# A change to a kernel

A Trainium2 kernel in raw Bass. Each change is traced through the code before it is run; then its result is given, and at the end why.

## The inputs

From the reference program:

~~~python
D_MODEL = 1024
BATCH = 1
SEQ = 1024
DEPTH = 1
GRID_W = 64
CTX_LEN = 256
HEAD_DIM = 64
DIFF_HEADS = 4
DIFF_V_DIM = 2 * HEAD_DIM
GQA_HEADS = 8
GQA_KV_HEADS = 2
MIX_WIDTH = DIFF_HEADS * DIFF_V_DIM + GQA_HEADS * HEAD_DIM
IN_SIZES = (DIFF_HEADS * 2 * HEAD_DIM, DIFF_HEADS * 2 * HEAD_DIM, DIFF_HEADS * DIFF_V_DIM,
            GQA_HEADS * HEAD_DIM, GQA_KV_HEADS * HEAD_DIM, GQA_KV_HEADS * HEAD_DIM)
IN_WIDTH = sum(IN_SIZES)
ROPE_THETA = 10000.0
Q_BLOCK = 128
N_EXPERTS = 64
N_GROUPS = 8
TOPK_GROUPS = 4
TOP_K = 8
EXPERT_DIM = 256
SHARED_DIM = 256
ROUTED_SCALE = 2.5
EXPERT_BLOCK = 256
N_MOD = 6
EPS = 1e-6
kernel_name = "hybrid_diffattn_gqa_moe_dit_block"
_drawn_inputs = setup_inputs
def setup_inputs(seed: int = 0) -> dict:
    key = jax.random.key(seed)
    ks = jax.random.split(key, 32)
    f32 = jnp.float32
    def nrm(k, shape, scale):
        return jax.random.normal(k, shape, f32) * scale
    def gain(k, shape):
        return 1.0 + 0.1 * jax.random.normal(k, shape, f32)
    L, D = DEPTH, D_MODEL
    return {
        "x": nrm(ks[0], (BATCH, SEQ, D), 1.0),
        "c": nrm(ks[1], (BATCH, D), 1.0),
        "ctx": nrm(ks[2], (BATCH, CTX_LEN, D), 1.0),
        "c_ctx": nrm(ks[3], (D,), 1.0),
        "w_mod": nrm(ks[4], (L, D, N_MOD * D), D ** -0.5),
        "b_mod": nrm(ks[5], (L, N_MOD * D), 0.02),
        "g_pre_mix": gain(ks[6], (L, D)),
        "g_post_mix": gain(ks[7], (L, D)),
        "w_in": nrm(ks[8], (L, D, IN_WIDTH), D ** -0.5),
        "q_norm_g": gain(ks[9], (L, HEAD_DIM)),
        "k_norm_g": gain(ks[10], (L, HEAD_DIM)),
        "lambda_q1": nrm(ks[11], (L, HEAD_DIM), 0.1),
        "lambda_k1": nrm(ks[12], (L, HEAD_DIM), 0.1),
        "lambda_q2": nrm(ks[13], (L, HEAD_DIM), 0.1),
        "lambda_k2": nrm(ks[14], (L, HEAD_DIM), 0.1),
        "subln_g": gain(ks[15], (L, DIFF_V_DIM)),
        "w_out": nrm(ks[16], (L, MIX_WIDTH, D), MIX_WIDTH ** -0.5),
        "g_pre_ffn": gain(ks[17], (L, D)),
        "g_post_ffn": gain(ks[18], (L, D)),
        "w_router": nrm(ks[19], (L, D, N_EXPERTS), D ** -0.5),
        "router_bias": nrm(ks[20], (L, N_EXPERTS), 0.01),
        "w_exp_gate": nrm(ks[21], (L, N_EXPERTS, D, EXPERT_DIM), D ** -0.5),
        "w_exp_up": nrm(ks[22], (L, N_EXPERTS, D, EXPERT_DIM), D ** -0.5),
        "w_exp_down": nrm(ks[23], (L, N_EXPERTS, EXPERT_DIM, D), EXPERT_DIM ** -0.5),
        "w_sh_gate": nrm(ks[24], (L, D, SHARED_DIM), D ** -0.5),
        "w_sh_up": nrm(ks[25], (L, D, SHARED_DIM), D ** -0.5),
        "w_sh_down": nrm(ks[26], (L, SHARED_DIM, D), SHARED_DIM ** -0.5),
    }
def setup_inputs(seed=0):
    import zlib
    import numpy as np
    out = dict(_drawn_inputs(seed))
    spreads = {}
    factors = {}
    for name, (base, spread) in spreads.items():
        noise = np.random.default_rng([zlib.crc32(name.encode()), seed]).standard_normal(out[name].shape)
        drawn = base * np.exp(spread * noise) if base else spread * noise
        out[name] = __import__('jax').numpy.asarray(drawn.astype(out[name].dtype))
    for name, factor in factors.items():
        out[name] = (out[name] * factor).astype(out[name].dtype)
    return out
~~~

## The kernel

This version passes the check below. Parts that the changes do not touch are left out, as marked.

~~~python
import math
from contextlib import ExitStack
import numpy as np
import concourse.bass as bass
from concourse import mybir
F32 = mybir.dt.float32
BF16 = mybir.dt.bfloat16
I32 = mybir.dt.int32
U32 = mybir.dt.uint32
ALU = mybir.AluOpType
ACT = mybir.ActivationFunctionType
AX = mybir.AxisListType
P = 128
D = 1024
KD = D // P
SEQ, CTX = 1024, 256
# ... lines 17 to 19 left out
HD = 64
DH, GH, GKV = 4, 8, 2
NP = 8
NH = 2 * NP
# ... lines 24 to 27 left out
E, FE = 64, 256
NG, TOPG, TOPK = 8, 4, 8
# ... lines 30 to 35 left out
NBLK = SEQ * TOPK // P + E
WS = 4
NPC = 6
SCALE = HD ** -0.5
# ... lines 40 to 42 left out
    def sb(self, st, name, shape, dt=F32):
        return st.enter_context(self.nc.sbuf_tensor(name, shape, dt))
    def pb(self, st, name, shape, dt=F32):
        return st.enter_context(self.nc.psum_tensor(name, shape, dt))
    def sem(self, st, name):
        return st.enter_context(self.nc.semaphore(name))
def chain(eng, s, start=0):
    n = [0]
    def step(ins):
        n[0] += 1
        ins.then_inc(s, 1)
        eng.wait_ge(s, start + n[0])
    step.n = n
    return step
A1, B1, A1C, B1C, A2, B2, G1, G2 = range(8)
def modulation(b, a, ident, rows, nlam, mhalf, w_in, s_win):
    nc = b.nc
    SL, SW = 2, 512
    NS = 6 * D // SW
    with ExitStack() as ph:
# ... lines 63 to 93 left out
        def _(sp):
# ... lines 95 to 99 left out
            with sp.Fori(1, NS // SL) as i:
                for u in range(SL):
                    sp.wait_ge(s_prod, i * SL + (u - SL + 1))
                    sp.dma_start(ring[:, u], wm[:, :, ds(i * (SL * SW) + u * SW, SW)]).then_inc(s_slab[u], 16)
            sp.dma_start(w_in[:], a["w_in"][0].rearrange("(k p) n -> p k n", p=P)).then_inc(s_win, 16)
        @block.scalar
        def _(act):
            act.dma_start(ident[:], a["k_ident"]).then_inc(s_small, 16)
            act.dma_start(sel[:], a["k_select"]).then_inc(s_small, 16)
            act.dma_start(brow[:], a["b_mod"].broadcast_to([2, 6 * D])).then_inc(s_small, 16)
            for j, g in enumerate(("g_pre_mix", "g_post_mix", "g_pre_ffn", "g_post_ffn")):
                act.dma_start(grow[:, j], a[g].broadcast_to([2, D])).then_inc(s_small, 16)
# ... lines 112 to 114 left out
            act.activation(sg[:], cs[:], ACT.Exp, scale=-1.0).then_inc(s_exp, 1)
            act.wait_ge(s_lam, 1)
            act.activation(lamt[:, 2:4], lamt[:, 0:2], ACT.Exp).then_inc(s_exp, 1)
            for n in range(1, 16, 2):
                act.wait_ge(s_bc, n + 1)
                r, h = divmod(n, 2)
                act.activation(rows[:, r, h * 512:(h + 1) * 512], ps[:, n % 8], ACT.Copy).then_inc(s_out, 1)
        @block.vector
        def _(dve):
# ... lines 124 to 132 left out
            nc.vector.tensor_reduce(lamt[:, 0:2], lamj[:], AX.X, ALU.add).then_inc(s_lam, 1)
# ... lines 134 to 137 left out
            with dve.Fori(0, NS // SL) as i:
                for u in range(SL):
                    dve.wait_ge(s_prod, i * SL + u + 1)
                    at = i * (SL * SW) + u * SW
                    nc.vector.tensor_tensor(mflat[:, ds(at, SW)], ps[0:2, u], brow[:, ds(at, SW)], ALU.add).then_inc(s_row, 1)
# ... lines 143 to 173 left out
def projections(b, a, ident, rows, mhalf, w_in, s_win, kT, vv, qT_d):
    nc = b.nc
    TURNS = KT_N // 2
    with ExitStack() as ph:
# ... lines 178 to 217 left out
        def _(sp):
# ... lines 219 to 223 left out
            def turn(i, last):
                if not last:
                    for u in range(2):
                        sp.wait_ge(s_T, i * NGR + (HG[u] + 2))
                        sp.dma_start(xt[u][:], xa[ds(i * (2 * P) + (2 + u) * P, P), :]).then_inc(s_x[u], 16)
                for u in range(2):
                    if not last:
                        sp.wait_ge(s_rope, i * 2 + (u + 1))
                        sp.dma_start(rt[u][:], rope[ds(i * (2 * P) + (2 + u) * P, P)]).then_inc(s_rt[u], 16)
# ... lines 233 to 240 left out
        def _(act):
            def square(i, u):
# ... lines 243 to 245 left out
                act.activation(junk[:], xt[u][:], ACT.Square, scale=D ** -0.5, accum_out=ssq[:, u, 0:1]).then_inc(s_sq, 1)
            def out_h(i, u):
                for g in range(2):
                    act.wait_ge(s_T, i * NGR + (HG[u] + g + 1))
                    act.activation(hT[u][:, 4 * g:4 * g + 4], psT[:, (HG[u] + g) % 3].rearrange("p (k n) -> p k n", k=4),
                                   ACT.Copy).then_inc(s_Te, 1)
# ... lines 252 to 268 left out
            def out_qk(i, u):
                for g, (cols, kind, at) in enumerate(QKG):
# ... lines 271 to 280 left out
                    act.activation(dst, src, ACT.Copy).then_inc(s_Te, 1)
            def turn(i, last):
# ... lines 283 to 301 left out
        def _(pool):
            def rstd_h(i, u, own):
                pool.wait_ge(s_sq, i * 2 + (u + 1))
                nc.gpsimd.tensor_tensor(ssq[:, u, 1:2], ssq[:, u, 0:1], mhalf[:, 16:17], ALU.add).then_inc(s_pool, 1)
                pool.wait_ge(s_pool, own)
                nc.gpsimd.tensor_tensor(ssq[:, u, 1:2], ssq[:, u, 1:2], mhalf[:, 0:1], ALU.pow).then_inc(s_rh, 1)
            def rstd_heads(i, u, own):
                pool.wait_ge(s_hv, i * 2 + (u + 1))
                nc.gpsimd.tensor_tensor(hss[:, 16:26], hss[:, 0:10], mhalf[:, 16:26], ALU.add).then_inc(s_pool, 1)
                pool.wait_ge(s_pool, own)
                nc.gpsimd.tensor_tensor(hss[:, 16:26], hss[:, 16:26], mhalf[:, 0:10], ALU.pow).then_inc(s_rr, 1)
            def turn(i, last):
# ... lines 314 to 324 left out
        def _(dve):
            STEPS = 2 * (1 + 6 + 1)
            def make_h(step, u, i):
# ... lines 328 to 331 left out
                nc.vector.tensor_tensor(xt[u][:], xt[u][:], rows[:, rb], ALU.add).then_inc(s_h, 1)
            def rotary(step, u, i):
# ... lines 334 to 361 left out
                nc.vector.tensor_tensor(t1[:], t1[:], t2[:], ALU.add).then_inc(s_rope, 1)
            def turn(i, last, base):
# ... lines 364 to 379 left out
        def _(pe):
# ... lines 381 to 410 left out
            def turn(i):
# ... lines 412 to 420 left out
def attention(b, a, ident, nlam, mhalf, kT, vv, qT_d, o_d):
    nc = b.nc
    CW = [(0, 512), (512, 512), (1024, 256)]
    with ExitStack() as ph:
# ... lines 425 to 470 left out
        def _(pool):
            pool.sem_inc(s_obfree, 1)
            with pool.Fori(0, NT) as i:
# ... lines 474 to 478 left out
                pool.sem_inc(s_carry, 1)
                pool.dma_start(o_d[ds(i * P, P), :], ob[:]).then_inc(s_od, 16)
                pool.wait_ge(s_od, i * 16 + 16)
                pool.sem_inc(s_obfree, 1)
        @block.scalar
        def _(act):
            act.sem_inc(s_exp, 3)
            with act.Fori(0, NT) as i:
                def exps(k):
                    act.wait_ge(s_nb, i * NH + (k + 1))
                    for j, (o, w) in enumerate(CW):
                        act.activation(pr[:, k % 2, o:o + w], psS[:, j, 0:w], ACT.Exp, bias=nb[:, k % 4:k % 4 + 1],
                                       scale=SCALE, accum_out=sm[:, k % 4, j:j + 1]).then_inc(s_exp, 1)
                exps(0)
                for k in range(NH):
                    for j in (0, 2):
                        o, w = CW[j]
                        act.wait_ge(s_tp, i * C3 + (3 * k + j + 1))
                        act.activation(pT[:, k % 2, o // P:(o + w) // P], psP[:, j, 0:w].rearrange("p (t n) -> p t n", n=P),
                                       ACT.Copy).then_inc(s_pta, 1)
# ... lines 499 to 501 left out
        def _(dve):
            dve.sem_inc(s_of, 2)
            dve.wait_ge(s_g, 16)
            first = chain(dve, s_dve)
            first(nc.vector.tensor_scalar_mul(sg[:], sg[:], 1.0 - LAM_INIT))
            STEPS = NH * 3 + DH * (2 + 3) + GH * 2
            with dve.Fori(0, NT) as i:
# ... lines 509 to 518 left out
                def finish(k):
# ... lines 520 to 527 left out
                    elif p < DH:
                        step(nc.vector.tensor_tensor(rs[:, 2:3], r, nlam[:], ALU.mult))
                        dve.wait_ge(s_of, i * NH + (k + 2))
                        nc.vector.scalar_tensor_tensor(o2[:], psO[:, k % 2, 0:DIFF_V], rs[:, 2:3], o1[:], ALU.mult, ALU.add).then_inc(s_of, 1)
                        dve.wait_ge(s_of, i * NH + (k + 3))
                        nc.vector.tensor_tensor_reduce(out=oj[:], in0=o2[:], in1=o2[:], scale=1.0 / DIFF_V, scalar=EPS,
                                                       op0=ALU.mult, op1=ALU.add, accum_out=rs[:, 3:4]).then_inc(s_ov, 1)
# ... lines 535 to 537 left out
                    else:
                        j = p - DH
                        at = 512 + (j + 4 * h) * HD
                        nc.vector.tensor_scalar_mul(ob[:, at:at + HD], psO[:, k % 2, 0:HD], r).then_inc(s_of, 1)
# ... lines 542 to 588 left out
def output_and_router(b, a, ident, rows, mhalf, x1, entry, mask, o_d, h2_d, y_d):
    nc = b.nc
    TURNS = NT // 2
    with ExitStack() as ph:
# ... lines 593 to 604 left out
        yb = [b.sb(ph, f"y_shared{u}", [P, D]) for u in range(2)]
        aT = b.sb(ph, "act_T", [P, 2, P])
# ... lines 607 to 615 left out
        psY = b.pb(ph, "ps_y", [P, 4, 512])
        psR = b.pb(ph, "ps_r", [P, 512])
        psG = b.pb(ph, "ps_g", [P, 512])
        S = {n: b.sem(ph, "r_" + n) for n in (
            "weights", "T", "Te", "proj", "sqP", "rs1", "x1", "sqX", "rs2", "h2", "logit", "expR", "gu", "expG",
            "act", "down", "yout", "routed", "h2_stored", "y_stored", "dve", "pool", "hold", "carry")}
# ... lines 622 to 628 left out
        def _(sp):
# ... lines 630 to 632 left out
            with sp.Fori(0, TURNS - 1) as i:
                for u in range(2):
                    sp.wait_ge(S["T"], i * GR + (GO[u] + 2))
                    sp.dma_start(ot[u][:], o_d[ds(i * (2 * P) + (2 + u) * P, P), :]).then_inc(s_o[u], 16)
                    sp.wait_ge(S["x1"], i * 2 + (u + 1))
                    sp.dma_start(xr[u][:], a["tokens"][ds(i * (2 * P) + (CTX + (2 + u) * P), P), :]).then_inc(s_xr[u], 16)
        @block.gpsimd
        def _(pool):
            with pool.Fori(0, TURNS) as i:
                for u in range(2):
                    m = ms[:, u]
                    pool.wait_ge(S["sqP"], i * 4 + (2 * u + 2))
                    nc.gpsimd.tensor_tensor(m[:, 2:3], m[:, 0:1], m[:, 1:2], ALU.add).then_inc(S["pool"], 1)
                    pool.wait_ge(S["pool"], i * 6 + (3 * u + 1))
                    nc.gpsimd.tensor_tensor(m[:, 3:4], m[:, 2:3], mhalf[:, 16:17], ALU.add).then_inc(S["pool"], 1)
# ... lines 648 to 650 left out
                    nc.gpsimd.tensor_tensor(m[:, 6:7], m[:, 5:6], mhalf[:, 16:17], ALU.add).then_inc(S["pool"], 1)
# ... lines 652 to 654 left out
                    pool.sem_inc(S["carry"], 1)
                    pool.dma_start(h2_d[ds(i * (2 * P) + u * P, P), :], h2[u][:]).then_inc(S["h2_stored"], 16)
                for u in range(2):
                    pool.wait_ge(S["yout"], i * 2 + (u + 3))
                    pool.sem_inc(S["carry"], 1)
                    pool.dma_start(y_d[ds(i * (2 * P) + u * P, P), :], yb[u][:]).then_inc(S["y_stored"], 16)
                pool.wait_ge(S["h2_stored"], i * 32 + 32)
                pool.wait_ge(S["y_stored"], i * 32 + 32)
                pool.sem_inc(S["hold"], 1)
        @block.scalar
        def _(act):
# ... lines 666 to 670 left out
            act.dma_start(bias[:], a["router_bias"].broadcast_to([P, E])).then_inc(S["weights"], 16)
            act.sem_inc(S["Te"], 2)
            act.sem_inc(S["yout"], 2)
            act.sem_inc(S["expR"], 1)
            with act.Fori(0, TURNS) as i:
                def out_T(dst, n, w=4):
                    act.wait_ge(S["T"], i * GR + (n + 1))
                    act.activation(dst, psT[:, n % 2, 0:w * P].rearrange("p (k n) -> p k n", n=P), ACT.Copy).then_inc(S["Te"], 1)
                def squares(u):
# ... lines 680 to 685 left out
                    act.activation(junk[:], x1[:, ds(i * 2 + u, 1)].rearrange("p o n -> p (o n)"), ACT.Square,
                                   scale=D ** -0.5, accum_out=ms[:, u, 5:6]).then_inc(S["sqX"], 1)
                    act.wait_ge(S["sqX"], i * 2 + (u + 1))
                def exps(u):
                    act.wait_ge(S["logit"], i * 2 + (u + 1))
                    act.activation(sc[:, u], psR[:, 0:E], ACT.Exp, scale=-1.0).then_inc(S["expR"], 1)
                    act.wait_ge(S["gu"], i * 2 + (u + 1))
                    act.activation(ga[u][:], psG[:, 0:FE], ACT.Exp, scale=-1.0).then_inc(S["expG"], 1)
                def y_out(u):
                    for h in range(2):
                        act.wait_ge(S["down"], i * 4 + (2 * u + h + 1))
# ... lines 697 to 709 left out
                for u in range(2):
                    out_T(aT[:], GA[u], 2)
# ... lines 712 to 715 left out
        def _(dve):
            STEPS = 2 * (2 + 3 + 23)
            dve.sem_inc(S["hold"], 1)
            dve.sem_inc(S["act"], 1)
            dve.wait_ge(S["weights"], NW * 16)
            with dve.Fori(0, TURNS) as i:
                step = chain(dve, S["dve"], i * STEPS)
                def residual(u):
                    X = x1[:, ds(i * 2 + u, 1)].rearrange("p o n -> p (o n)")
                    dve.wait_ge(s_xr[u], i * 16 + 16)
                    dve.wait_ge(S["rs1"], i * 2 + (u + 1))
                    Y = psY[:, 2 * u:2 * u + 2].rearrange("p b n -> p (b n)")
                    step(nc.vector.scalar_tensor_tensor(tmp[:], Y, ms[:, u, 4:5], rows[:, G1], ALU.mult, ALU.mult))
                    nc.vector.tensor_tensor(X, tmp[:], xr[u][:], ALU.add).then_inc(S["x1"], 1)
# ... lines 730 to 734 left out
                    nc.vector.tensor_tensor(h2[u][:].rearrange("p (k q) -> p q k", k=KD), tmp[:].rearrange("p (q k) -> p q k", k=KD),
                                            rows[:, B2].rearrange("p (q k) -> p q k", k=KD), ALU.add).then_inc(S["h2"], 1)
# ... lines 737 to 742 left out
                def route(u):
                    def steph(ins):
                        step(ins)
                        dve.sem_inc(S["carry"], 1)
# ... lines 747 to 750 left out
                    steph(nc.vector.tensor_tensor(sel, s, bias[:], ALU.add))
# ... lines 752 to 754 left out
                    steph(nc.vector.tensor_tensor(r8[:, 0], g8[:, :, 0], g8[:, :, 1], ALU.add))
# ... lines 756 to 759 left out
                    step(nc.vector.tensor_scalar(r8[:, 4], r8[:, 3], -1.0, BIG, ALU.add, ALU.mult))
# ... lines 761 to 764 left out
                    steph(nc.vector.tensor_tensor(v3(m), v3(m), pen, ALU.add))
# ... lines 766 to 768 left out
                    M = mask[:, ds(i * 2 + u, 1)].rearrange("p o e -> p (o e)")
                    nc.vector.tensor_copy(M, rw[:, 3])
                    step(nc.vector.tensor_tensor_reduce(out=W, in0=s, in1=rw[:, 3], scale=1.0, scalar=0.0, op0=ALU.mult,
                                                        op1=ALU.add, accum_out=r8[:, 1, 0:1]))
                    step(nc.vector.reciprocal(r8[:, 1, 1:2], r8[:, 1, 0:1]))
                    step(nc.vector.tensor_scalar(W, W, r8[:, 1, 1:2], ROUTED_SCALE, ALU.mult, ALU.mult))
                    EN = entry[:, ds(i * 2 + u, 1)].rearrange("p o e c -> p (o e) c")
# ... lines 776 to 787 left out
                assert step.n[0] == STEPS, step.n[0]
        @block.tensor
        def _(pe):
            pe.wait_ge(S["weights"], NW * 16)
            with pe.Fori(0, TURNS) as i:
                def free(n):
                    pe.wait_ge(S["Te"], i * GR + (n + 1))
                def t8(src, n0):
                    for g in range(2):
                        free(n0 + g)
                        for k in range(4):
                            c = (4 * g + k) * P
                            last = nc.tensor.transpose(psT[:, (n0 + g) % 2, k * P:(k + 1) * P], src[:, c:c + P], ident[:])
                        last.then_inc(S["T"], 1)
                for u in range(2):
# ... lines 803 to 806 left out
                    for h in range(2):
                        for k in range(KD):
                            last = nc.tensor.matmul(psY[:, 2 * u + h], oT[u][:, k], w_o[:, k, h * 512:(h + 1) * 512],
                                                    start=(k == 0), stop=(k == KD - 1))
                        last.then_inc(S["proj"], 1)
                for u in range(2):
# ... lines 813 to 816 left out
                    for k in range(KD):
                        last = nc.tensor.matmul(psR[:, 0:E], hT[u][:, k], w_r[:, k], start=(k == 0), stop=(k == KD - 1))
# ... lines 819 to 822 left out
                    last.then_inc(S["gu"], 1)
                for u in range(2):
                    pe.wait_ge(S["act"], i * 2 + (u + 2))
                    free(GA[u])
                    for k in range(2):
                        last = nc.tensor.transpose(psT[:, GA[u] % 2, k * P:(k + 1) * P], ga[u][:, k * P:(k + 1) * P], ident[:])
                    last.then_inc(S["T"], 1)
                    pe.wait_ge(S["Te"], i * GR + (GA[u] + 3))
                    for h in range(2):
                        for k in range(2):
                            last = nc.tensor.matmul(psY[:, 2 * u + h], aT[:, k], w_d[:, k, h * 512:(h + 1) * 512],
                                                    start=(k == 0), stop=(k == 1))
                        last.then_inc(S["down"], 1)
def routing_tables(b, a, ident, entry, mask, rank, tab):
    nc = b.nc
    with ExitStack() as ph:
        before = b.sb(ph, "before", [P, P])
# ... lines 840 to 842 left out
        w = b.sb(ph, "table_work", [P, 12, E])
        one = b.sb(ph, "ones_row", [P, E])
        ci = b.sb(ph, "count_int", [P, E], I32)
# ... lines 846 to 862 left out
        def _(pool):
# ... lines 864 to 867 left out
            nc.gpsimd.tensor_copy(entry[:, :, :, 1].rearrange("p t e -> p (t e)"), part[:].broadcast_to([P, NT * E]))
        @block.vector
        def _(dve):
# ... lines 871 to 878 left out
            step(nc.vector.scalar_tensor_tensor(rk, ps[:], 1.0, mf, ALU.add, ALU.mult))
            step(nc.vector.tensor_scalar_add(rk, rk, -1.0))
            cf, nbk, cum, ne, od, cmp, t0, t1, t2, t3 = (w[:, j] for j in range(10))
            step(nc.vector.tensor_scalar_add(cf, pc[:, 0:E], P - 1.0))
            step(nc.vector.tensor_copy(ci[:], cf))
            step(nc.vector.tensor_single_scalar(ci[:], ci[:], 7, ALU.arith_shift_right))
            step(nc.vector.tensor_copy(nbk, ci[:]))
            step(nc.vector.tensor_tensor_scan(cum, one[:], nbk, 0.0, ALU.mult, ALU.add))
            step(nc.vector.tensor_scalar_min(ne, nbk, 1.0))
            step(nc.vector.tensor_tensor_scan(od, one[:], ne, 0.0, ALU.mult, ALU.add))
            lastb, pcl, st, p3 = (col[:, j:j + 1] for j in range(4))
            step(nc.vector.tensor_scalar_add(lastb, cum[:, E - 1:E], -1.0))
            step(nc.vector.tensor_tensor(pcl, part[:], lastb, ALU.min))
            step(nc.vector.tensor_scalar(cmp, cum, pcl, None, ALU.is_le))
            step(nc.vector.tensor_tensor(t0, cmp, nbk, ALU.mult))
            step(nc.vector.tensor_tensor(t1, cmp, ne, ALU.mult))
            step(nc.vector.reduce_sum(cl[:, 0:1], cmp, AX.X))
            step(nc.vector.reduce_sum(st, t0, AX.X))
            step(nc.vector.reduce_sum(cl[:, 2:3], t1, AX.X))
            step(nc.vector.tensor_tensor(cl[:, 1:2], part[:], st, ALU.subtract))
            step(nc.vector.tensor_scalar_min(cl[:, 1:2], cl[:, 1:2], 8.0))
            step(nc.vector.tensor_scalar(t2, od, part[:], None, ALU.is_le))
            step(nc.vector.reduce_sum(cl[:, 3:4], t2, AX.X))
            step(nc.vector.tensor_scalar_add(p3, part[:], -(WS - 1.0)))
            step(nc.vector.tensor_scalar(t3, od, p3, None, ALU.is_le))
            step(nc.vector.tensor_tensor(t3, t3, nbk, ALU.mult))
            step(nc.vector.reduce_sum(cl[:, 4:5], t3, AX.X))
            step(nc.vector.tensor_scalar_min(cl[:, 3:4], cl[:, 3:4], E - 1.0))
            nc.vector.tensor_copy(cl[:, 5:6], lastb).then_inc(s_col, 1)
            dve.wait_ge(s_row, 1)
            for c in range(6):
                nc.vector.tensor_copy(tab[0:1, c, 0:P], pt[0:1, c // 3, (c % 3) * P:(c % 3 + 1) * P])
                step(nc.vector.tensor_copy(tab[0:1, c, P:P + 8],
                                           pt[0:1, c // 3, (c % 3 + 1) * P - 1:(c % 3 + 1) * P].broadcast_to([1, 8])))
# ... lines 913 to 918 stand in the diff
            for t in range(NT):
                nc.tensor.matmul(ps[:, t * E:(t + 1) * E], bb[:], mask[:, t], start=True, stop=(t == 0))
                for q in range(t):
                    nc.tensor.matmul(ps[:, t * E:(t + 1) * E], ones[:], mask[:, q], start=False, stop=(q == t - 1))
            for t in range(NT):
                last = nc.tensor.matmul(pc[:, 0:E], ones[:], mask[:, t], start=(t == 0), stop=(t == NT - 1))
            last.then_inc(s_rk, 2)
            pe.wait_ge(s_col, 1)
            for c in range(6):
                last = nc.tensor.matmul(pt[0:1, c // 3, (c % 3) * P:(c % 3 + 1) * P], cl[:, c:c + 1], ident[:],
                                        start=True, stop=True)
# ... lines 930 to 954 stand in the diff
        psY = b.pb(ph, "ps_ye", [P, 2, 512])
# ... lines 956 to 971 stand in the diff
            sp.dma_start(part[:, 0:1], a["k_part"]).then_inc(S["const"], 16)
            loaded = sp.value_load(tab[0:1, 5, 1:2], min_val=1, max_val=E)
            def load(n, u):
                e = read(sp, 3, n, E - 1)
                sp.dma_start(wgu[:, u, :, 0:FE], a["w_exp_gate"][0, ds(e, 1)].rearrange("o (p k) n -> (o p) k n", k=KD)).then_inc(s_w[u], 16)
                sp.dma_start(wgu[:, u, :, FE:], a["w_exp_up"][0, ds(e, 1)].rearrange("o (p k) n -> (o p) k n", k=KD)).then_inc(s_w[u], 16)
                sp.dma_start(wdn[:, u], a["w_exp_down"][0, ds(e, 1)].rearrange("o (k p) n -> p (o k) n", p=P)).then_inc(s_w[u], 16)
            load(0, 0)
            with sp.Fori(0, E // WS) as i:
                for u in range(WS):
                    n = i * WS + (u + 1)
                    with sp.If(n < loaded):
                        done = read(sp, 4, n, NBLK)
                        sp.wait_ge(S["dn"], done * 2 + 1)
                        load(n, (u + 1) % WS)
                        sp.wait_ge(s_w[u], i * 48 + 48)
                        sp.sem_inc(S["landed"], 1)
            for u in range(WS):
                with sp.If(((loaded + (WS - 1)) & (WS - 1)) == u):
                    sp.wait_ge(s_w[u], ((loaded + (WS - 1)) // WS) * 48)
# ... lines 992 to 1020 stand in the diff
                act.wait_ge(S["xT"], n * 2 + 1)
                act.activation(hT[:, 0:4], psX[:, 0].rearrange("p (k n) -> p k n", n=P), ACT.Copy).then_inc(S["hTa"], 1)
            def out_exp(n):
                act.wait_ge(S["gu"], n + 1)
                act.activation(ga[:], psG[:, 0:FE], ACT.Exp, scale=-1.0).then_inc(S["exp"], 1)
# ... lines 1026 to 1038 stand in the diff
            out_a(0)
# ... lines 1040 to 1047 stand in the diff
                e = read(dve, 0, n, E - 1)
                j = read(dve, 1, n, 8)
                if not head:
# ... lines 1051 to 1061 stand in the diff
                step(nc.vector.tensor_tensor(tk[:, 1:2], tk[:, 1:2], part[:, 1:2], ALU.mult))
                step(nc.vector.tensor_tensor(T, tk[:, 0:1], tk[:, 1:2], ALU.add))
# ... lines 1064 to 1071 stand in the diff
            def gate(n, step):
                dve.wait_ge(S["exp"], n + 1)
                step(nc.vector.tensor_scalar_add(gb[:], ga[:], 1.0))
# ... lines 1075 to 1101 stand in the diff
        def _(pe):
            def pieces(n, head=False):
                e = read(pe, 0, n, E - 1)
                pe.wait_ge(S["oh"], n + 1)
                if not head:
                    pe.wait_ge(S["piecesout"], n)
                for t in range(NT):
# ... lines 1109 to 1120 stand in the diff
                pe.wait_ge(S["landed"], q + 1)
                pe.wait_ge(S["hTa"], n + 1)
                pe.wait_ge(S["hTd"], n + 1)
                for k in range(KD):
# ... lines 1125 to 1155 stand in the diff
    nc = b.nc
    with ExitStack() as ph:
        yt = b.sb(ph, "y_tiles", [P, NT, D])
        junk = b.sb(ph, "f_square", [P, 2, D], BF16)
        ms = b.sb(ph, "f_mean", [P, 3, NT])
        s_y = [b.sem(ph, f"y_loaded{t}") for t in range(NT)]
        s_sq = b.sem(ph, "f_sq")
        s_rs = b.sem(ph, "f_rs")
        s_pool = b.sem(ph, "f_pool")
        s_o = b.sem(ph, "f_out")
        s_dve = b.sem(ph, "f_dve")
        s_st = b.sem(ph, "f_stored")
        block = ph.enter_context(nc.Block())
        @block.sync
        def _(sp):
            for t in range(NT):
                sp.dma_start(yt[:, t], y_d[t * P:(t + 1) * P, :]).then_inc(s_y[t], 16)
            for t in range(NT):
                sp.wait_ge(s_o, t + 1)
                sp.dma_start(out[0, t * P:(t + 1) * P, :], yt[:, t]).then_inc(s_st, 16)
            sp.wait_ge(s_st, NT * 16)
        @block.scalar
        def _(act):
            for t in range(NT):
                act.wait_ge(s_y[t], 16)
                if t >= 2:
                    act.wait_ge(s_sq, t - 1)
                act.activation(junk[:, t % 2], yt[:, t], ACT.Square, scale=D ** -0.5, accum_out=ms[:, 0, t:t + 1]).then_inc(s_sq, 1)
        @block.gpsimd
        def _(pool):
            for t in range(NT):
                pool.wait_ge(s_sq, t + 1)
                nc.gpsimd.tensor_tensor(ms[:, 1, t:t + 1], ms[:, 0, t:t + 1], mhalf[:, 16:17], ALU.add).then_inc(s_pool, 1)
# ... lines 1189 to 1191 left out
        def _(dve):
            step = chain(dve, s_dve)
            for t in range(NT):
                dve.wait_ge(s_rs, t + 1)
                step(nc.vector.scalar_tensor_tensor(yt[:, t], yt[:, t], ms[:, 2, t:t + 1], rows[:, G2], ALU.mult, ALU.mult))
                nc.vector.tensor_tensor(yt[:, t], yt[:, t], x1[:, t], ALU.add).then_inc(s_o, 1)
def ds(start, size):
    return bass.ds(start, size)
def program(nc, a, out):
    b = Build(nc)
    qT_d = nc.dram_tensor("qT_scratch", [KT_N, P, NP * P], F32).ap()
    o_d = nc.dram_tensor("o_scratch", [SEQ, D], F32).ap()
    h2_d = nc.dram_tensor("h2_scratch", [SEQ, D], F32).ap()
    y_d = nc.dram_tensor("y_scratch", [SEQ + P, D], F32).ap()
    with ExitStack() as top:
        ident = b.sb(top, "ident", [P, P])
        rows = b.sb(top, "mod_rows", [P, 8, D])
# ... lines 1209 to 1211 left out
        with ExitStack() as kv:
            with ExitStack() as ph:
                w_in = ph.enter_context(nc.sbuf_tensor("w_in_sb", [P, KD, INW], F32, side="right"))
                modulation(b, a, ident, rows, nlam, mhalf, w_in, s_win)
                kT = b.sb(kv, "kT", [P, 5, KEYS])
                vv = b.sb(kv, "values", [P, KT_N, VW])
                projections(b, a, ident, rows, mhalf, w_in, s_win, kT, vv, qT_d)
            attention(b, a, ident, nlam, mhalf, kT, vv, qT_d, o_d)
        x1 = b.sb(top, "x1", [P, NT, D])
        entry = b.sb(top, "entries", [P, NT, E, NPC], BF16)
        mask = b.sb(top, "chosen", [P, NT, E], BF16)
        output_and_router(b, a, ident, rows, mhalf, x1, entry, mask, o_d, h2_d, y_d)
        rank = b.sb(top, "rank", [P, NT, E])
        tab = b.sb(top, "block_table", [1, 6, P + 8], I32)
        routing_tables(b, a, ident, entry, mask, rank, tab)
        experts(b, a, ident, entry, rank, tab, h2_d, y_d)
        final(b, a, rows, mhalf, x1, y_d, out)
def rope_table():
    n = HD // 4
    inv = np.float32(10000.0) ** (-np.arange(n, dtype=np.float32) / np.float32(n))
    row = np.repeat(np.arange(SEQ // GRID_W), GRID_W).astype(np.float32)[:, None] * inv
    col = np.tile(np.arange(GRID_W), SEQ // GRID_W).astype(np.float32)[:, None] * inv
    t = np.zeros((KEYS, 2, HD), np.float32)
    t[:, 0] = 1.0
    t[CTX:, 0] = np.concatenate([np.cos(row)] * 2 + [np.cos(col)] * 2, axis=1)
    t[CTX:, 1] = np.concatenate([-np.sin(row), np.sin(row), -np.sin(col), np.sin(col)], axis=1)
    return t
def kernel(**inputs):
# ... lines 1240 to 1243 left out
    host["tokens"] = np.concatenate([np.asarray(inputs["ctx"])[0], np.asarray(inputs["x"])[0]], axis=0)
    select = np.zeros((2, 2, P), np.float32)
    select[0, 0] = select[1, 1] = 1.0
    tok = np.arange(P)
# ... lines 1248 to 1250 left out
    host["k_before"] = (tok[:, None] < tok[None, :]).astype(np.float32)
# ... lines 1252 to 1258 left out
    out = nc.dram_tensor("out", (1, SEQ, D), F32, kind="ExternalOutput").ap()
# ... lines 1260 to 1262 left out
~~~

## The check

Each version is built for the chip and then run in the instruction-level simulator with its race detector on. The run must end, and the outputs must be finite and agree with the reference within bounds. A version can fail by a data race, a semaphore race, a deadlock, NaN or inf, wrong values, a read of memory that it has not written, or a refusal by the build. The simulator fills memory that was never written with NaN and refuses most reads of bytes that still belong to an earlier tile.

## Change 1, to the kernel above

~~~diff
--- before.py
+++ after.py
@@ -913,6 +913,8 @@
             step(nc.vector.tensor_scalar_add(cl[0:1, 0:1], cum[0:1, E - 1:E], 0.0))
             step(nc.vector.tensor_copy(tab[0:1, 5, 0:1], cl[0:1, 0:1]))
             step(nc.vector.tensor_copy(tab[0:1, 5, 1:2], od[0:1, E - 1:E]))
+            step(nc.vector.tensor_scalar_add(tab[0:1, 5, 2:3], tab[0:1, 5, 0:1], 1))
+            nc.vector.tensor_single_scalar(tab[0:1, 5, 2:3], tab[0:1, 5, 2:3], 1, ALU.arith_shift_right)
         @block.tensor
         def _(pe):
             pe.wait_ge(s_cst, 1)
@@ -930,25 +932,27 @@
             last.then_inc(s_row, 1)
 def experts(b, a, ident, entry, rank, tab, h2_d, y_d):
     nc = b.nc
+    RING = 8
     with ExitStack() as ph:
         wgu = b.sb(ph, "w_gate_up", [P, WS, KD, 2 * FE])
         wdn = b.sb(ph, "w_down", [P, WS, 2, D])
         count = b.sb(ph, "count_row", [P, 9 * P])
         part = b.sb(ph, "partition_p", [P, 2])
         oh = b.sb(ph, "one_hot", [P, NT, P], BF16)
-        xg = b.sb(ph, "gathered", [P, D])
+        xg = [b.sb(ph, f"gathered{u}", [P, D]) for u in range(2)]
         hT = b.sb(ph, "gatheredT", [P, KD, P])
         ga = b.sb(ph, "e_gate_a", [P, FE])
         gb = b.sb(ph, "e_gate_b", [P, FE])
         aT = b.sb(ph, "e_act_T", [P, 2, P])
-        yb = b.sb(ph, "e_y", [P, D])
+        yb = [b.sb(ph, f"e_y{u}", [P, D]) for u in range(2)]
         pc = b.sb(ph, "e_pieces", [P, 8])
         tk = b.sb(ph, "e_token", [P, 4])
-        wr = b.sb(ph, "e_weight_ring", [P, 4])
-        sr = b.sb(ph, "e_target_ring", [P, 4])
-        wn = b.sb(ph, "e_weight", [P, 1])
-        ti = b.sb(ph, "e_gather_index", [P, 1], U32)
-        si = b.sb(ph, "e_target_index", [P, 1], U32)
+        wr = b.sb(ph, "e_weight_ring", [P, RING])
+        sr = b.sb(ph, "e_target_ring", [P, RING])
+        wn = b.sb(ph, "e_weight", [P, 2])
+        zero = b.sb(ph, "e_zero", [P, D])
+        ti = [b.sb(ph, f"e_gather_index{u}", [P, 1], U32) for u in range(2)]
+        si = [b.sb(ph, f"e_target_index{u}", [P, 1], U32) for u in range(2)]
         psX = b.pb(ph, "ps_x", [P, 2, 512])
         psG = b.pb(ph, "ps_gu", [P, 512])
         psA = b.pb(ph, "ps_a", [P, 512])
@@ -956,16 +960,17 @@
         psI = b.pb(ph, "ps_i", [P, 512])
         S = {n: b.sem(ph, "e_" + n) for n in (
             "const", "oh", "pieces", "piecesout", "tok", "gather", "xT", "hTa", "hTd", "gu", "exp", "act", "aTp",
-            "aT", "dn", "y0", "y1", "target", "scat", "scatok", "landed", "dve", "zero")}
+            "aT", "dn", "y0", "y1", "target", "scat", "scatok", "landed", "dve", "carry", "zeroed")}
         s_w = [b.sem(ph, f"e_weights_loaded{u}") for u in range(WS)]
         block = ph.enter_context(nc.Block())
         def read(eng, c, at, hi):
             return eng.value_load(tab[0:1, c, ds(at, 1)], min_val=0, max_val=hi)
         def blocks(eng, body):
-            total = eng.value_load(tab[0:1, 5, 0:1], min_val=1, max_val=NBLK - 1)
-            with eng.Fori(0, total) as n:
-                body(n)
-            return total
+            turns = eng.value_load(tab[0:1, 5, 2:3], min_val=1, max_val=NBLK // 2)
+            with eng.Fori(0, turns) as i:
+                for u in range(2):
+                    body(i * 2 + u, u)
+            return turns
         @block.sync
         def _(sp):
             sp.dma_start(count[:], a["k_count"]).then_inc(S["const"], 16)
@@ -992,29 +997,32 @@
                     sp.sem_inc(S["landed"], 1)
         @block.gpsimd
         def _(pool):
-            def gather(n, first=False):
+            def gather(n, u, first=False):
                 pool.wait_ge(S["tok"], n + 1)
                 if not first:
-                    pool.wait_ge(S["xT"], n * 2)
-                pool.sem_inc(S["zero"], 1)
-                pool.indirect_dma_start(xg[:], None, h2_d, bass.IndirectOffsetOnAxis(ap=ti[:, 0:1], axis=0),
+                    pool.wait_ge(S["xT"], n * 2 - 2)
+                pool.sem_inc(S["carry"], 1)
+                pool.indirect_dma_start(xg[u][:], None, h2_d, bass.IndirectOffsetOnAxis(ap=ti[u][:, 0:1], axis=0),
                                         bounds_check=SEQ - 1).then_inc(S["gather"], 16)
-            def body(n):
-                gather(n + 3)
-                pool.wait_ge(S["y0"], n + 1)
-                pool.wait_ge(S["y1"], n + 1)
-                pool.wait_ge(S["target"], n + 1)
-                pool.sem_inc(S["zero"], 1)
-                pool.indirect_dma_start(y_d, bass.IndirectOffsetOnAxis(ap=si[:, 0:1], axis=0), yb[:], None,
-                                        bounds_check=SEQ + P - 1, compute_op=ALU.add).then_inc(S["scat"], 16)
+            def body(n, u):
+                gather(n + 3, 1 - u)
                 pool.wait_ge(S["scat"], n * 16 + 16)
                 pool.sem_inc(S["scatok"], 1)
+                pool.wait_ge(S["y0"], n + 2)
+                pool.wait_ge(S["y1"], n + 2)
+                pool.sem_inc(S["carry"], 1)
+                pool.indirect_dma_start(y_d, bass.IndirectOffsetOnAxis(ap=si[u][:, 0:1], axis=0), yb[u][:], None,
+                                        bounds_check=SEQ + P - 1, compute_op=ALU.add).then_inc(S["scat"], 16)
+            nc.gpsimd.memset(zero[:], 0.0).then_inc(S["zeroed"], 1)
+            pool.wait_ge(S["zeroed"], 1)
+            pool.dma_start(y_d[SEQ:SEQ + P, :], zero[:]).then_inc(S["scat"], 16)
             pool.sem_inc(S["scatok"], 1)
-            gather(0, True)
-            gather(1)
-            gather(2)
-            total = blocks(pool, body)
-            pool.wait_ge(S["gather"], total * 16 + 48)
+            gather(0, 0, True)
+            gather(1, 1, True)
+            gather(2, 0)
+            turns = blocks(pool, body)
+            pool.wait_ge(S["gather"], turns * 32 + 48)
+            pool.wait_ge(S["scat"], turns * 32 + 16)
         @block.scalar
         def _(act):
             def out_x(n):
@@ -1026,13 +1034,14 @@
             def out_a(n):
                 act.wait_ge(S["aTp"], n + 1)
                 act.activation(aT[:], psA[:, 0:2 * P].rearrange("p (k n) -> p k n", n=P), ACT.Copy).then_inc(S["aT"], 1)
-            def body(n):
+            def body(n, u):
                 out_exp(n + 1)
-                out_x(n + 2)
                 act.wait_ge(S["target"], n + 1)
                 act.wait_ge(S["dn"], n * 2 + 2)
-                act.activation(yb[:, 0:512], psY[:, 0], ACT.Copy, scale=wn[:, 0:1]).then_inc(S["y0"], 1)
+                act.activation(yb[u][:, 0:512], psY[:, 0], ACT.Copy, scale=wn[:, u:u + 1]).then_inc(S["y0"], 1)
+                out_x(n + 2)
                 out_a(n + 1)
+            act.sem_inc(S["y0"], 1)
             out_x(0)
             out_exp(0)
             out_x(1)
@@ -1040,8 +1049,9 @@
             blocks(act, body)
         @block.vector
         def _(dve):
-            HEAD, STEPS = 1 + 3 * 6 + 3, 3 + 6 + 1
+            HEAD, STEPS = 1 + 4 * 6 + 3, 3 + 6 + 1
             dve.wait_ge(S["const"], 32)
+            dve.sem_inc(S["y1"], 1)
             first = chain(dve, S["dve"])
             first(nc.vector.tensor_scalar_add(part[:, 1:2], part[:, 0:1], float(SEQ)))
             def one_hot(n, head=False):
@@ -1051,11 +1061,11 @@
                     dve.wait_ge(S["pieces"], n)
                 nc.vector.tensor_tensor(oh[:], count[:, ds(j * P, P)].unsqueeze(1).broadcast_to([P, NT, P]),
                                         rank[:, :, ds(e, 1)].broadcast_to([P, NT, P]), ALU.is_equal).then_inc(S["oh"], 1)
-            def indices(n, step, head=False):
+            def indices(n, u, step, head=False):
                 dve.wait_ge(S["pieces"], n + 1)
                 nc.vector.tensor_copy(pc[:, 0:NPC], psI[:, 0:NPC]).then_inc(S["piecesout"], 1)
                 dve.wait_ge(S["piecesout"], n + 1)
-                at = n & 3
+                at = n & (RING - 1)
                 W, T = wr[:, ds(at, 1)], sr[:, ds(at, 1)]
                 step(nc.vector.scalar_tensor_tensor(tk[:, 0:1], pc[:, 0:1], float(P), pc[:, 1:2], ALU.mult, ALU.add))
                 step(nc.vector.tensor_scalar(tk[:, 1:2], pc[:, NPC - 1:NPC], -1.0, 1.0, ALU.mult, ALU.add))
@@ -1064,8 +1074,8 @@
                 step(nc.vector.tensor_tensor(tk[:, 2:3], pc[:, 2:3], pc[:, 3:4], ALU.add))
                 step(nc.vector.tensor_tensor(W, tk[:, 2:3], pc[:, 4:5], ALU.add))
                 if not head:
-                    dve.wait_ge(S["gather"], n * 16)
-                nc.vector.tensor_copy(ti[:], tk[:, 0:1]).then_inc(S["tok"], 1)
+                    dve.wait_ge(S["gather"], n * 16 - 16)
+                nc.vector.tensor_copy(ti[u][:], tk[:, 0:1]).then_inc(S["tok"], 1)
             def out_x(n):
                 dve.wait_ge(S["xT"], n * 2 + 2)
                 nc.vector.tensor_copy(hT[:, 4:8], psX[:, 1].rearrange("p (k n) -> p k n", n=P)).then_inc(S["hTd"], 1)
@@ -1075,27 +1085,30 @@
                 step(nc.vector.reciprocal(gb[:], gb[:]))
                 step(nc.vector.tensor_tensor(gb[:], gb[:], psG[:, 0:FE], ALU.mult))
                 nc.vector.tensor_tensor(ga[:], gb[:], psG[:, FE:2 * FE], ALU.mult).then_inc(S["act"], 1)
-            def body(n):
+            def body(n, u):
                 step = chain(dve, S["dve"], n * STEPS + HEAD)
-                one_hot(n + 3)
+                dve.wait_ge(S["scatok"], n + 1)
+                step(nc.vector.tensor_copy(wn[:, u:u + 1], wr[:, ds(n & (RING - 1), 1)]))
+                nc.vector.tensor_copy(si[u][:], sr[:, ds(n & (RING - 1), 1)]).then_inc(S["target"], 1)
                 gate(n + 1, step)
-                indices(n + 3, step)
+                dve.wait_ge(S["dn"], n * 2 + 3)
+                nc.vector.tensor_scalar_mul(yb[u][:, 512:1024], psY[:, 1], wn[:, u:u + 1]).then_inc(S["y1"], 1)
                 out_x(n + 2)
-                dve.wait_ge(S["scatok"], n + 1)
-                step(nc.vector.tensor_copy(wn[:], wr[:, ds(n & 3, 1)]))
-                nc.vector.tensor_copy(si[:], sr[:, ds(n & 3, 1)]).then_inc(S["target"], 1)
-                dve.wait_ge(S["dn"], n * 2 + 3)
-                nc.vector.tensor_scalar_mul(yb[:, 512:1024], psY[:, 1], wn[:, 0:1]).then_inc(S["y1"], 1)
+                indices(n + 4, u, step)
+                one_hot(n + 5)
                 assert step.n[0] == STEPS
             one_hot(0, True)
-            indices(0, first, True)
+            indices(0, 0, first, True)
             one_hot(1)
-            indices(1, first)
+            indices(1, 1, first, True)
             out_x(0)
             one_hot(2)
-            indices(2, first)
+            indices(2, 0, first)
+            one_hot(3)
             gate(0, first)
+            indices(3, 1, first)
             out_x(1)
+            one_hot(4)
             assert first.n[0] == HEAD
             blocks(dve, body)
         @block.tensor
@@ -1109,12 +1122,12 @@
                     last = nc.tensor.matmul(psI[:, 0:NPC], oh[:, t], entry[:, t, ds(e, 1)].rearrange("p o c -> p (o c)"),
                                             start=(t == 0), stop=(t == NT - 1))
                 last.then_inc(S["pieces"], 1)
-            def t_x(n):
+            def t_x(n, u):
                 pe.wait_ge(S["gather"], n * 16 + 16)
                 for g in range(2):
                     for k in range(4):
                         c = (4 * g + k) * P
-                        last = nc.tensor.transpose(psX[:, g, k * P:(k + 1) * P], xg[:, c:c + P], ident[:])
+                        last = nc.tensor.transpose(psX[:, g, k * P:(k + 1) * P], xg[u][:, c:c + P], ident[:])
                     last.then_inc(S["xT"], 1)
             def gate_up(n):
                 q = read(pe, 2, n, E - 1)
@@ -1125,31 +1138,35 @@
                     last = nc.tensor.matmul(psG[:], hT[:, k], wgu[:, ds(q & (WS - 1), 1), k].rearrange("p o n -> p (o n)"),
                                             start=(k == 0), stop=(k == KD - 1))
                 last.then_inc(S["gu"], 1)
+            def down(n):
+                q = read(pe, 2, n, E - 1)
+                pe.wait_ge(S["aT"], n + 1)
+                pe.wait_ge(S["y0"], n + 1)
+                pe.wait_ge(S["y1"], n + 1)
+                for h in range(2):
+                    for k in range(2):
+                        last = nc.tensor.matmul(psY[:, h], aT[:, k], wdn[:, ds(q & (WS - 1), 1), k, h * 512:(h + 1) * 512].rearrange("p o n -> p (o n)"),
+                                                start=(k == 0), stop=(k == 1))
+                    last.then_inc(S["dn"], 1)
             def t_a(n):
                 pe.wait_ge(S["act"], n + 1)
                 for k in range(2):
                     last = nc.tensor.transpose(psA[:, k * P:(k + 1) * P], ga[:, k * P:(k + 1) * P], ident[:])
                 last.then_inc(S["aTp"], 1)
-            def body(n):
-                pieces(n + 3)
+            def body(n, u):
                 gate_up(n + 1)
-                t_x(n + 2)
-                q = read(pe, 2, n, E - 1)
-                pe.wait_ge(S["aT"], n + 1)
-                pe.wait_ge(S["scatok"], n + 1)
-                for h in range(2):
-                    for k in range(2):
-                        last = nc.tensor.matmul(psY[:, h], aT[:, k], wdn[:, ds(q & (WS - 1), 1), k, h * 512:(h + 1) * 512].rearrange("p o n -> p (o n)"),
-                                                start=(k == 0), stop=(k == 1))
-                    last.then_inc(S["dn"], 1)
+                down(n)
+                t_x(n + 2, u)
+                pieces(n + 4)
                 t_a(n + 1)
             pe.sem_inc(S["dn"], 1)
             pieces(0, True)
             pieces(1)
-            t_x(0)
+            t_x(0, 0)
             pieces(2)
             gate_up(0)
-            t_x(1)
+            pieces(3)
+            t_x(1, 1)
             t_a(0)
             blocks(pe, body)
 def final(b, a, rows, mhalf, x1, y_d, out):
~~~

### Trace

1. The diff, in order.
   - `routing_tables`: two ops write `tab[0:1, 5, 2:3]`, the turn count; the second has no increment.
   - Buffers: `xg`, `yb`, `ti`, `si` become pairs, `wn` gets two columns, `wr`/`sr` go from 4 to 8 slots, `zero` is new.
   - Semaphores: "zero" becomes "carry", and "zeroed" is new.
   - `blocks` runs two bodies a trip.
   - Pool: `gather` alternates buffers and waits `xT` at `n * 2 - 2`. The scatter's own wait moves to the next body. A DMA of `zero` goes to the spare rows of `y_d`.
   - Scalar: `y0` is seeded with 1 and `out_x` moves later.
   - Vector: the body is reordered, and `indices` waits `gather` at `n * 16 - 16`.
   - Tensor: `down` is split out, and `t_x` reads `xg[u]`.

2. Turn count. `tab[0:1, 5, 2:3]` gets total + 1, then a shift right by 1, in int32, the same form as the shift on `ci`. NBLK = 1024 * 8 / 128 + 64 = 128, so total is at most 127 and turns at most 64 = `NBLK // 2`. The first op is stepped before the second reads. The second is the last Vector instruction of its block, so its result reaches `value_load` only across the block's end. The Pool copy into `entry`, also unincremented and also last in its block, relies on that same boundary; the printed lines show no more.

3. An odd total runs one extra body. The highest table index is 127 + 5 = 132, inside P + 8 = 136. For column p = total, `pcl` clamps to the last block while `part - st` does not, so j moves one block past the expert's last, capped at 8. Ranks there match nothing. Pieces are then 0, the weight is 0, and the target falls on a spare row SEQ + p. Finite and harmless, provided the spare rows are set: `zero` is memset, waited on, then stored, and scatter 0 waits `scat` at 16.

4. Vector step counts. `indices` has 6 steps and `gate` 3. HEAD = 1 + 4 * 6 + 3 = 28 matches one first step, four `indices` and one `gate`. A body has 1 + 3 + 6 = 10 = STEPS. The asserts hold.

5. Space in bytes per partition. Experts: wgu 65536, wdn 32768, count 4608, oh 2048, xg 8192, hT 4096, ga, gb and aT 3072, yb 8192, zero 4096, small ones about 144: 132752. Outer: ident 512, rows 32768, x1 32768, entry 6144, mask 1024, rank 2048, tab 3264: 78528. The sum is 211280, and the usable space is about 208 KiB. About 1.5 KB remains for `mhalf`, `nlam` and padding. Their declarations are left out; `mhalf` shows columns to 26, about a hundred bytes. This is tight, with no overflow shown.

6. Scatter side: can `yb[u]`, `si[u]` or `wn[u]` be rewritten too soon? Vector body n waits `scatok` at n + 1. The seed gives 1, and body n - 1 of Pool adds the next after `scat` reaches (n - 1) * 16 + 16, meaning the zero store plus scatters 0..n-2. Scatter n - 2 used the same u, so its reads have ended. Scatter n is issued only after `scat` reached n * 16 + 16, so one `scat` DMA is outstanding at a time and each wait is exact. The final wait, turns * 32 + 16, is the full sum. This side closes.

7. PSUM and hT. `down(n)` waits `y0` and `y1` at n + 1; with the seeds those are the evacuations of block n - 1. `t_x(n + 2)` follows `gate_up(n + 1)`, which waited `hTa` and `hTd` at n + 2, so `psX` is free. Vector's `out_x(n + 2)` follows `gate(n + 1)`, which waited `exp`; `exp` follows `gu`, so `hT` is free. Scalar's `out_x` follows `out_exp` for the same effect. `aT` is rewritten after `aTp`, which Tensor raises behind `down(n)`. All ordered.

8. Deadlock over the head. `indices(2)` needs `gather` at 16, which gather 0 supplies. Gather 2 needs `xT` at 2, from `t_x(0)`. `indices(3)` needs `gather` at 32, and `t_x(1)` needs the same. `pieces(4)` in body 0 needs `oh` at 5, given by `one_hot(4)`, which needs `pieces(3)`. No cycle.

9. Gather side: does a count still name one DMA? Pool's head issues `gather(0, 0, True)` and `gather(1, 1, True)`. Both skip the `xT` wait. Gather 1 waits only `tok` at 2, raised by `indices(1, 1, first, True)`; with `head` true that skips the `gather` wait. Its other waits are `pieces` at 2 and `piecesout`, and Tensor runs `pieces(0)`, `pieces(1)` before `t_x(0)`. Nothing on that path waits for gather 0. Both DMAs can therefore be in flight, each adding to `S["gather"]`.

10. The waits over that pair. `t_x(0)` does `pe.wait_ge(S["gather"], 0 * 16 + 16)` and reads `xg[0]`. The Trainium skill's DMA page says that each of the 16 engines posts its own +1, and that a wait for 16 with two DMAs sharing one semaphore can pass on a mix. For instance, 10 from gather 0 and 6 from gather 1 make 16 while `xg[0]` still lacks six engines' rows. `indices(2)` waits the same 16 before rewriting `ti[0]`, which gather 0 may still be using.

11. Does the steady state restore order? In the original, gather n waited `xT` at n * 2, hence `t_x(n - 1)`, hence gather n - 1 finished: one in flight. Now gather n + 4 waits `xT` at 2n + 6, so only `t_x(n + 2)` and gather n + 2 are finished. Its token needs `gather` at (n + 3) * 16, again only through n + 2. Pool's intervening waits are for `scat`, `y0` and `y1` of block n, and Tensor's `down(n)` precedes `t_x(n + 2)`, so these do not imply gather n + 3. Gathers n + 3 and n + 4 overlap, and `t_x(n + 3)` waits for 16n + 64, which either can help fill.

12. Could one Pool queue make this exact? The same skill page states that completion is not ordered between DMAs across the 16 engines, and that only the full 16 means all data landed. In the unchanged code, some tiles loaded together have a semaphore each, as with `s_x[u]` and `s_y[t]`; waits on shared ones, such as `h2_stored`, take the whole sum. The `gather` waits are now intermediate sums.

13. Forecast. Counts, ring slots, the spare rows and the scatter order hold; space is tight without a shown overflow. The fault met first is the `gather` semaphore in the head: waits for 16 that increments of gathers 0 and 1 can both meet, followed by the same ambiguity every turn. The unsafe reads of `xg` and rewrites of `ti` follow from that wait, so a semaphore race is expected ahead of a plain data race.

Verdict before the run: it fails with a semaphore race (chance of passing: 10 in 100).

### Result

The version failed with a semaphore race.

~~~text
SemaphoreRace: PE (I-5179) waits for semaphore $189 e_gather >= 16, which can be met by Pool (I-4372) (incremented it to 16) and also by Pool (I-4377) (incremented it to 32): on hardware the wait may pass after either.
~~~

## Trying a fix

Steps 9 and 10 found this fault. The message's PE wait for `e_gather` >= 16 is `t_x(0)`'s; Pool I-4372, reaching 16, is gather 0, and I-4377, reaching 32, is gather 1. Each buffer parity needs its own semaphore, which also cures step 11's later turns.

~~~diff
--- before.py
+++ after.py
@@ -960,5 +960,5 @@
         psI = b.pb(ph, "ps_i", [P, 512])
         S = {n: b.sem(ph, "e_" + n) for n in (
-            "const", "oh", "pieces", "piecesout", "tok", "gather", "xT", "hTa", "hTd", "gu", "exp", "act", "aTp",
+            "const", "oh", "pieces", "piecesout", "tok", "gather0", "gather1", "xT", "hTa", "hTd", "gu", "exp", "act", "aTp",
             "aT", "dn", "y0", "y1", "target", "scat", "scatok", "landed", "dve", "carry", "zeroed")}
         s_w = [b.sem(ph, f"e_weights_loaded{u}") for u in range(WS)]
@@ -1004,5 +1004,5 @@
                 pool.sem_inc(S["carry"], 1)
                 pool.indirect_dma_start(xg[u][:], None, h2_d, bass.IndirectOffsetOnAxis(ap=ti[u][:, 0:1], axis=0),
-                                        bounds_check=SEQ - 1).then_inc(S["gather"], 16)
+                                        bounds_check=SEQ - 1).then_inc(S[f"gather{u}"], 16)
             def body(n, u):
                 gather(n + 3, 1 - u)
@@ -1022,5 +1022,6 @@
             gather(2, 0)
             turns = blocks(pool, body)
-            pool.wait_ge(S["gather"], turns * 32 + 48)
+            pool.wait_ge(S["gather0"], turns * 16 + 32)
+            pool.wait_ge(S["gather1"], turns * 16 + 16)
             pool.wait_ge(S["scat"], turns * 32 + 16)
         @block.scalar
@@ -1075,5 +1076,5 @@
                 step(nc.vector.tensor_tensor(W, tk[:, 2:3], pc[:, 4:5], ALU.add))
                 if not head:
-                    dve.wait_ge(S["gather"], n * 16 - 16)
+                    dve.wait_ge(S[f"gather{u}"], n * 8 - 8 * u)
                 nc.vector.tensor_copy(ti[u][:], tk[:, 0:1]).then_inc(S["tok"], 1)
             def out_x(n):
@@ -1124,5 +1125,5 @@
                 last.then_inc(S["pieces"], 1)
             def t_x(n, u):
-                pe.wait_ge(S["gather"], n * 16 + 16)
+                pe.wait_ge(S[f"gather{u}"], n * 8 + (16 - 8 * u))
                 for g in range(2):
                     for k in range(4):
~~~

Gather n + 2 waits for `xT` from `t_x(n)`, which waited for gather n, so each parity has one gather in flight. With n = 2m + u, `t_x` waits for 16m + 16 and `indices` for 16m. The 3 + 2 * turns gathers split into turns + 2 even and turns + 1 odd, as the final waits state. The patch adds one semaphore and no SBUF. The main risk is a second fault that the early stop hid, perhaps in seeded counts. Chance of passing: 84 in 100.

The patched version passed the check.

The run confirms that two counts, one per buffer parity, end the semaphore race, and that no second fault lay behind it in the simulator; the patched version was not run on a chip. The patch cures the fault. Two gathers into different buffers may still overlap, and no part of the change is given up. The hunks passed together, so none is proven alone.

## Why change 1 failed

The deciding rule is in the message and in the Trainium skill's DMA page: engines post their +1s independently, so two DMAs in flight on one semaphore can fill a count together. Before the change, `pool.wait_ge(S["xT"], n * 2)` held each gather after the first until the previous block's transposes, and so its gather, had finished. By that page a chip could transpose stale rows of `xg[0]`, and the wait before `ti[0]` is rewritten no longer names gather 0; this was not run on a chip.

The trace in hindsight. The forecast was right. Steps 9 and 10 decided it, and step 11 recounts correctly and showed that the head alone was not the place to mend. Step 5's 211280 bytes also recounts, but it left `mhalf`, `nlam` and padding open; the build went through, which settles the space. Step 2 rested on what a block's end orders, which the printed lines do not state. The patched version keeps that shift, the spare-row store and the scatter order and passed, which settles them for the simulator only.

To carry over. When a change double-buffers a DMA, check whether waits dropped for the second buffer were what kept one transfer outstanding per semaphore. If two can now overlap, an intermediate count no longer names which one landed.
